# A change to a kernel

A Trainium2 kernel in raw Bass. Each change is traced through the code before it is run; then its result is given, and at the end why.

## The inputs

From the reference program:

~~~python
D_MODEL = 1024
BATCH = 1
SEQ = 512
DEPTH = 2
PLE_DIM = 256
ROPE_THETA = 500000.0
MAX_POS_OFFSET = 4096
A_HEAD_DIM = 64
A_HEADS = D_MODEL // (2 * A_HEAD_DIM)
A_ROT = A_HEAD_DIM // 4
A_PATTERNS = ((128, 1), (512, 4), (2048, 16))
B_HEADS = D_MODEL // 128
B_Q_LORA = 3 * D_MODEL // 8
B_KV_LORA = D_MODEL // 4
B_NOPE = 64
B_ROPE = 32
B_V = 64
C_HEAD_DIM = 64
C_HEADS = D_MODEL // (2 * C_HEAD_DIM)
C_ROT = C_HEAD_DIM // 4
D_FF = 256 * math.ceil(8 * D_MODEL / 3 / 256)
CONV_WIDTH = 3
Q_BLOCK = 128
LN_EPS = 1e-5
RMS_EPS = 1e-6
NEG_INF = -1e30
N_AB = (DEPTH + 1) // 2
N_C = DEPTH // 2
ALPHA = (2 * DEPTH) ** 0.25
BETA = (8 * DEPTH) ** -0.25
A_WIDTH = A_HEADS * A_HEAD_DIM
AB_IN = 3 * A_WIDTH + B_Q_LORA + B_KV_LORA + B_ROPE
AB_MIX = A_WIDTH + B_HEADS * B_V
C_QK = C_HEADS * 2 * C_HEAD_DIM
C_MIX = C_HEADS * 2 * C_HEAD_DIM
N_BRANCH = 4
BRANCH_WIDTH = D_MODEL // N_BRANCH
HEAD_DIM = 64
NSA_HEADS = BRANCH_WIDTH // HEAD_DIM
NSA_CMP_LEN = 32
def setup_inputs(seed=0):
    out = dict(first_inputs(seed))
    for name, value in second_inputs(seed + 1).items():
        if name != "x":
            out[name + "_2"] = value
    return out
def setup_inputs(seed=0):
    import zlib
    import numpy as np
    out = dict(_drawn_inputs(seed))
    spreads = {}
    factors = {'ab_q_norm': 8.0,
     'ab_kv_norm': 8.0,
     'c_subln': 8.0,
     'ffn_conv_b': 7.645,
     'cmp_pos_2': 5.358,
     'cmp_b1_2': 21.996,
     'cmp_b2_2': 8.0}
    for name, (base, spread) in spreads.items():
        noise = np.random.default_rng([zlib.crc32(name.encode()), seed]).standard_normal(out[name].shape)
        drawn = base * np.exp(spread * noise) if base else spread * noise
        out[name] = __import__('jax').numpy.asarray(drawn.astype(out[name].dtype))
    for name, factor in factors.items():
        out[name] = (out[name] * factor).astype(out[name].dtype)
    return out
~~~

## The kernel

This version passes the check below. Parts that the changes do not touch are left out, as marked.

~~~python
import math
from contextlib import ExitStack
import numpy as np
import concourse.bass as bass
from concourse import mybir
F32 = mybir.dt.float32
F32R = mybir.dt.float32r
BF16 = mybir.dt.bfloat16
I32 = mybir.dt.int32
ALU = mybir.AluOpType
ACT = mybir.ActivationFunctionType
AX_X = mybir.AxisListType.X
P = 128
S = 512
D = 1024
KD = D // P
ST = S // P
DEPTH = 2
HD = 64
A_HEADS = 8
B_HEADS, B_NOPE, B_ROPE, B_QK = 8, 64, 32, 96
Q_LORA, KV_LORA = 384, 256
C_HEADS = 8
FF = 256 * math.ceil(8 * D / 3 / 256)
KF = FF // P
# ... lines 26 to 29 left out
ROPE_THETA, MASK = 500000.0, -1e30
N_BRANCH, BW = 4, 256
CMP_N, CMP_LEN, CMP_STRIDE = 32, 32, 16
PAD = 16
RING = 2
BLK = 1024
KB = 256
class Tally:
    def __init__(self, keys=()):
        self.value = {}
        for key in keys:
            self.add(key)
    def add(self, key):
        assert key not in self.value, key
# ... lines 44 to 46 left out
C_ORDER = [t + 8 * part for t in range(C_HEADS) for part in range(2)]
# ... lines 48 to 54 stand in the diff
            keys += [("vC", i) for i in range(8)] + [("qkC", t) for t in C_ORDER]
        keys += [("mixout", layer, n) for n in range(KD)]
        keys += [("pleproj", layer, 0)]
        for f in range(KF):
            keys += [("gate", layer, f), ("up", layer, f)]
# ... lines 60 to 68 stand in the diff
            keys += [("merge", layer, n, i) for i in range(N_BRANCH)] + [("branch", layer, n)]
        keys += [("out2", layer, n) for n in range(KD)]
    return keys
BLOCKS = block_plan()
AT = {key: n for n, key in enumerate(BLOCKS)}
COLS = {}
# ... lines 75 to 81 left out
    COLS[_name] = _at
    _at += _width
NCOLS = _at
# ... lines 85 to 91 stand in the diff
    _at += _width
NTABS = _at
def _tile(w):
    k, n = w.shape
# ... lines 96 to 101 stand in the diff
    made = np.zeros((len(BLOCKS), P, BLK), np.float32)
    split2 = np.cumsum([256, 384, 12, 256, 768, 768, 4, 1024, 4096])
    def put(n, w):
        made[n, :, :w.shape[1]] = w
    for n, key in enumerate(BLOCKS):
        kind, at = key[0], key[1:]
        if kind == "vA":
            put(n, _tile(w_in[256 * at[0]:256 * at[0] + 256, 1024:1536]))
        elif kind == "qkA":
# ... lines 111 to 120 stand in the diff
            put(n, np.concatenate([_tile(v.reshape(Q_LORA, P)) for v in tiles[2 * at[0]:2 * at[0] + 2]], 1))
# ... lines 122 to 133 left out
        elif kind in ("gate", "up"):
# ... lines 135 to 138 left out
        elif kind == "plegate":
# ... lines 140 to 161 stand in the diff
            elif kind == "kskw":
# ... lines 163 to 182 left out
def column_pack(a):
    made = np.zeros((P, NCOLS), np.float32)
    def put(name, v):
        made[:, COLS[name]:COLS[name] + v.shape[1]] = v
# ... lines 187 to 195 left out
    for row in range(4):
# ... lines 197 to 203 left out
    for name, rot, width in (("inv_a", HD // 4, HD), ("inv_b", B_ROPE, B_ROPE)):
        inv = (np.float32(1.0) / np.float32(ROPE_THETA) ** (np.arange(0, rot, 2, dtype=np.float32) / np.float32(rot)))
        col = np.zeros(P, np.float32)
# ... lines 207 to 212 left out
        for row, of_q, of_k in ((0, (1, 0, 0), (0, 0, 1)), (1, (0, 1, 0), (0, 0, 1)), (2, (0, 0, 1), (-1, 0, 0)),
                                (3, (0, 0, 1), (0, -1, 0))):
# ... lines 215 to 218 left out
def table_pack():
    made = np.zeros((P, NTABS), np.float32)
    def put(name, v):
# ... lines 222 to 227 stand in the diff
        side = window // (2 * dilation)
        count += ((i - j) % dilation == 0) & (np.abs(i - j) <= side * dilation)
    log_count = np.where(count > 0, np.log(np.maximum(count, 1)), MASK).astype(np.float32)
# ... lines 231 to 233 left out
    full = np.zeros(P, np.float32)
# ... lines 235 to 253 left out
    made = np.zeros((P, DEPTH, 320), np.float32)
# ... lines 255 to 260 left out
def host_layout(a):
# ... lines 262 to 264 left out
    return {
# ... lines 266 to 268 left out
        "positions": c(np.broadcast_to(a["positions"], (P, S))),
# ... lines 270 to 275 stand in the diff
    }
# ... lines 277 to 279 left out
    for layer in range(DEPTH):
# ... lines 281 to 293 left out
    for layer in range(DEPTH):
# ... lines 295 to 297 left out
ROPE_AT = {key: n for n, key in enumerate(ROPES)}
# ... lines 299 to 312 left out
PLE_BANK, GATE_BANK = (4, 6, 0, 1), (5, 7, 2, 3)
SQUARES_ODD = 6
C_AHEAD = 5
C_LATER = C_ORDER[C_AHEAD:]
# ... lines 317 to 323 stand in the diff
    with ctx:
        def sb(name, shape, dt=F32):
            return ctx.enter_context(nc.sbuf_tensor(name, shape, dt))
        def sem(name):
            return ctx.enter_context(nc.semaphore(name))
        REGION = 134
# ... lines 330 to 335 stand in the diff
        cols = sb("cols", [P, NCOLS])
# ... lines 337 to 361 left out
        banks = ctx.enter_context(nc.psum_tensor("bank", [P, 8, S], F32))
        psum = [banks[:, i, :] for i in range(8)]
        def place(kb, *shape):
            at, n = int(kb * KB), int(np.prod(shape))
            assert at + n <= REGION * KB
            v = region[:, at:at + n]
            if len(shape) == 2:
                return v.rearrange("p (a b) -> p a b", a=shape[0])
            if len(shape) == 3:
                return v.rearrange("p (a b c) -> p a b c", a=shape[0], b=shape[1])
            if len(shape) == 4:
                return v.rearrange("p (a b c d) -> p a b c d", a=shape[0], b=shape[1], c=shape[2])
            return v
# ... lines 375 to 381 left out
        def col(name, i=0, rows=slice(0, P)):
            return cols[rows, COLS[name] + i:COLS[name] + i + 1]
        LATE_KB = REGION - (NTABS - TABS["cos2"]) / KB
        late = place(LATE_KB, NTABS - TABS["cos2"])
        def tab(name, width):
            if TABS[name] >= TABS["cos2"]:
                return late[:, TABS[name] - TABS["cos2"]:TABS[name] - TABS["cos2"] + width]
            return tabs[:, TABS[name]:TABS[name] + width]
        ident, ones = tab("ident", P), tab("ones", P)
# ... lines 391 to 396 left out
        mix = place(48, KD, S)
# ... lines 398 to 402 left out
        kpe = place(132, S)
        lat_square = z[:, 1:6, :]
        lat = mix[:, 3:8, :]
# ... lines 406 to 409 left out
        q_rope = place(124, 2, S)
# ... lines 411 to 416 stand in the diff
        square = place(112, KD, S)
# ... lines 418 to 426 left out
        gained = parts("gained", 80, KD, S)
# ... lines 428 to 431 left out
        first_p_parts = parts("first_p_weights", 64, BLK)
# ... lines 433 to 439 stand in the diff
        v_s = place(80, ST, HD)
# ... lines 441 to 459 left out
        for key, hi, lo in (("fq0", 72, rope_at), ("fq1", 74, rope_at + 4 * S), ("fk0", 76, std_at),
                            ("fk1", 78, region_at + 1024 * 108)):
# ... lines 462 to 467 left out
        full = [sem(f"slot{i}_full") for i in range(RING)]
        split_hi, split_ready = sem("split_hi"), sem("split_ready")
        hi_ready, parts_ready = sem("hi_ready"), sem("parts_ready")
        x_in = [sem(f"x_in{i}") for i in range(len(X_PIECES))]
        first_in, first_upper = sem("first_in"), sem("first_upper")
# ... lines 473 to 479 stand in the diff
        link_dve, link_act = sem("link_dve"), sem("link_act")
# ... lines 481 to 488 left out
        turned, pt_stored, weighed, attended = sem("turned"), sem("pt_stored"), sem("weighed"), sem("attended")
# ... lines 490 to 498 left out
        conv_mid2 = sem("conv_mid2")
# ... lines 500 to 505 stand in the diff
        constants_bf = sem("constants_bf")
        stored, prepared, spread = sem("stored"), sem("prepared"), sem("spread")
        hid_turned = sem("hid_turned")
# ... lines 509 to 513 left out
        T = {}
# ... lines 515 to 546 left out
        for layer in range(DEPTH):
            keys = [("mix", layer, n) for n in range(KD)] + [("p", layer)] + [("ln", 2 * layer, n) for n in range(KD)]
            keys += [("ln", 2 * layer + 1, n) for n in range(KD)]
            keys += [("x", 1, n) for n in range(KD if layer == 0 else 0)]
# ... lines 551 to 557 stand in the diff
        T["second"] = Tally([(key, layer) for layer in range(DEPTH) for key in SECOND_UPPER])
        T["stored"], T["prepared"] = Tally(), Tally()
        for layer in range(DEPTH):
# ... lines 561 to 591 left out
        def done(key):
            return AT[key] + 1
# ... lines 594 to 629 left out
        def _(pe):
            def half_of(n, h):
                pe.wait_ge(split_ready, 2 * n + (h + 1))
            def arrived(key, h=0):
                half_of(AT[key], h)
                return both(w_parts, np.s_[:, AT[key] % RING, :])
            def passes(bank, lhs, rhs, start, stop):
                pe.matmul(bank, lhs[0], rhs[0], start=start, stop=False, skip_group_check=True)
                pe.matmul(bank, lhs[0], rhs[1], start=False, stop=False, skip_group_check=True)
                return pe.matmul(bank, lhs[1], rhs[0], start=False, stop=stop, skip_group_check=True)
            def cols_of(pair, lo, n):
                return pair[0][:, lo:lo + n], pair[1][:, lo:lo + n]
            def project(key, bank, rhs, ready=None, halfway=None):
                w = arrived(key)
                for k in range(KD):
                    if k == KD // 2:
                        mm.then_inc(half_done, 1)
                        if halfway:
                            halfway()
                        arrived(key, 1)
                    if ready:
# ... lines 651 to 656 stand in the diff
                w = arrived(key, h)
                for k in range(h * KD // 2, (h + 1) * KD // 2):
                    mm = passes(bank, cols_of(w, k * P, P), rhs(k), k == 0, k == KD - 1)
                mm.then_inc((half_done, block_done)[h], 1)
# ... lines 661 to 1014 left out
            def mixer_a():
# ... lines 1016 to 1021 left out
                for n in range(5):
                    if n < 4:
                        pe.wait_ge(v_stored, T["v"][("A", n)])
# ... lines 1025 to 1039 stand in the diff
                    elif t == 1:
                        pe.wait_ge(rope_freed, ROPE_AT[("kpe",)] + 1)
                    else:
# ... lines 1043 to 1048 stand in the diff
                pe.wait_ge(parts_ready, T["parts"][("lat", 4)])
# ... lines 1050 to 1141 left out
            def sum_rms(i):
                pe.wait_ge(squares_summed, i + 1)
                mm = pe.matmul(psum[7][:], ones, early_sum, start=True, stop=False, skip_group_check=True)
                for n in range(EARLY_RMS[i], KD):
# ... lines 1146 to 1172 stand in the diff
                    mm = pe.transpose(psum[6][:, i * P:i * P + P], gate_sig[:, i * P:i * P + P], ident)
                mm.then_inc(spread, 1)
                pe.wait_ge(prepared, T["prepared"][("vsvw", layer)])
# ... lines 1176 to 1197 left out
            def project_second(layer):
                stored_at = lambda key: pe.wait_ge(stored, T["stored"][(key, layer)])
                prepared_at = lambda key: pe.wait_ge(prepared, T["prepared"][(key, layer)])
                rhs = moved
                unscaled = lambda k: both(gained, np.s_[:, k, :])
                if layer:
                    pe.wait_ge(x_next, KD * layer - KD + 5)
                else:
# ... lines 1206 to 1213 stand in the diff
                prepared_at("small")
                project(("nq", layer, 1), psum[1][:], rhs)
# ... lines 1216 to 1231 stand in the diff
                lo = layer * 320
# ... lines 1233 to 1376 left out
        def _(act):
# ... lines 1378 to 1417 left out
            def attention_c(units):
# ... lines 1419 to 1457 left out
                finish(units[-1])
# ... lines 1459 to 1464 stand in the diff
            def setup():
                load_x(act, 0)
                load_x(act, 1)
                def first_block_upper(s, h):
                    at = slice(h * BLK // 2, (h + 1) * BLK // 2)
                    act.wait_ge(first_in if (s, h) == (0, 0) else full[s], 16)
                    act.activation(w_parts[0][:, s, at], ring[:, s, at], ACT.Copy).then_inc(first_upper, 1)
                for n in range(KD):
# ... lines 1473 to 1475 left out
                    upper(("x", 0, n), moving[0][:, n, :], x[:, n, :])
# ... lines 1477 to 1482 stand in the diff
                act.dma_start(cmp_pos[:, :], dram["cmp_pos"]).then_inc(later_in, 16)
                act.dma_start(b2v[:, :], dram["b2v"]).then_inc(later_in, 16)
# ... lines 1485 to 1493 left out
            def mixer_a():
                act.wait_ge(constants_bf, 3)
                for n in range(5):
                    act.wait_ge(block_done, done(("lat", n)))
# ... lines 1498 to 1503 stand in the diff
                for h in range(B_HEADS):
                    act.wait_ge(block_done, done(("qup", 1 + h // 4)))
                    bank = psum[2 + h // 2 if h < 4 else 4 + h // 2]
                    act.activation(q_b[0:B_NOPE, h, :], bank[HD * (h % 2):HD * (h % 2) + HD, :], ACT.Copy,
                                   scale=B_QK ** -0.5).then_inc(qb_stored, 1)
                act.wait_ge(block_done, done(("kvk", 0)))
# ... lines 1510 to 1629 left out
            def gain(i, n):
# ... lines 1631 to 1634 left out
                if i < DEPTH:
                    act.activation(gained[0][:, n, :], x[:, n, :], ACT.Copy,
                                   scale=col("norm2_g", KD * i + n)).then_inc(hi_ready, 1)
                act.activation(z[:, n, :], x[:, n, :], ACT.Square).then_inc(squared, 1)
            def rms(i):
# ... lines 1640 to 1647 stand in the diff
                for n in range(KD - 1):
                    gain(DEPTH, n)
                act.activation(table_in[:, 1:2], col("eps_rms"), ACT.Sqrt)
                for h, tokens in enumerate(TOKENS):
                    act.wait_ge(last_added, h + 1)
                    act.activation(z[:, KD - 1, tokens], x[:, KD - 1, tokens], ACT.Square).then_inc(last_squared, 1)
# ... lines 1654 to 1664 stand in the diff
                at = lambda key: act.wait_ge(block_done, done(key))
                def upper_second(key, src, scale=1.0):
                    if key[0] == "n":
                        act.wait_ge(roped, ROPE_AT[(key, layer)] + 1)
                    act.activation(second_parts[key][0][:, :], src, ACT.Copy, scale=scale).then_inc(second_upper, 1)
# ... lines 1670 to 1688 stand in the diff
                for c, v in ((0, v_s), (1, v_w)):
                    store(v, psum[7][:].rearrange("p (t c d) -> p t c d", t=ST, c=2)[:, :, c, :])
# ... lines 1691 to 1710 stand in the diff
                store(hid_v, hidden[:, CMP_N:2 * CMP_N].unsqueeze(1).broadcast_to([P, 4, CMP_N]), ACT.Silu,
# ... lines 1712 to 1715 left out
                act.activation(kc, psum[7][:, 0:CMP_N], ACT.Identity, bias=col("cmp_b2k", layer)).then_inc(kc_raw, 1)
# ... lines 1717 to 1726 left out
                for g in range(4):
                    act.wait_ge(spread, 6 * layer + g + 3)
# ... lines 1729 to 1741 stand in the diff
                        t = n // 3 - 1
                        act.wait_ge(block_done, done(("sgate", layer, t)))
                        store(sg_raw[t], psum[7][:])
                attention([u for u in UNITS if len(u) == 3 and u[1] == layer], causal=True, between=gate_raw)
            def merge(layer):
# ... lines 1747 to 1773 left out
        def _(dve):
# ... lines 1775 to 1865 left out
            def setup():
# ... lines 1867 to 1901 left out
                dve.tensor_copy(ident_bf[:], ident).then_inc(constants_bf, 1)
                dve.tensor_copy(tri_bf[:], masks_in[:, S:S + P]).then_inc(constants_bf, 1)
# ... lines 1904 to 1910 stand in the diff
                for t in range(7):
                    scale = HD ** -0.5 if t < 4 else 1.0
                    dve.wait_ge(block_done, done(("qkA", t)))
# ... lines 1914 to 1941 left out
                def split(n):
                    dve.wait_ge(block_done, done(("qup", 2) if n < 3 else ("kvv", 0)))
                    dve.wait_ge(attended, GROUP_AT[("A" if n < 4 else "B", n % 4)] + 1)
                    split_here(("mix", 0, n), n, mix[:, n, :])
# ... lines 1946 to 1954 left out
                    def split(n=n):
                        if n == 0:
                            dve.wait_ge(block_done, done(("qkA", 7)))
                            dve.wait_ge(normed, T["normed"][("lat", 4)])
                        split_here(("lat", n), n, lat[:, n, :])
# ... lines 1960 to 2248 left out
                dve.scalar_tensor_tensor(out=lo, in0=x[:, n, :], scalar=col("norm2_g", KD * i + n), in1=hi.bitcast(F32),
                                         op0=ALU.mult, op1=ALU.subtract).then_inc(parts_ready, 1)
# ... lines 2251 to 2257 left out
            def rms(i):
                name, lo = ("norm2_g", KD * i) if i < DEPTH else ("final_g", 0)
                scaled_tiles = [(z[:, n, :] if i == DEPTH else psum[4 + n % 3][:], x[:, n, :]) for n in range(KD)]
                if i == DEPTH:
# ... lines 2262 to 2268 stand in the diff
                    scale_bank("kcvc", kcvc, psum[0])
# ... lines 2270 to 2301 left out
            def project_second(layer):
# ... lines 2303 to 2308 left out
                for j in range(2):
                    ins = dve.tensor_tensor(
                        blocks_x[:, 16 * j:16 * j + 16, 0:CMP_N - 1], by_16[:, :, j:j + CMP_N - 1],
                        pos[:, 16 * j:16 * j + 16].unsqueeze(2).broadcast_to([P, 16, CMP_N - 1]), ALU.add)
                ins.then_inc(prepared, 1)
                dve.wait_ge(late_in, 16)
                cos2, sin2 = tab("cos2", S), tab("sin2", S)
                dve.wait_ge(parts_ready, T["parts"][("h2", layer, KD - 1)])
                keys, summed_keys = ("kskw", layer), psum[4 + ROPE_AT[("kskw", layer)] % 2][:]
                dve.wait_ge(prepared, T["prepared"][("kskw", layer)])
# ... lines 2319 to 2330 stand in the diff
                    dve.scalar_tensor_tensor(out=lo[:, :], in0=src, scalar=scale, in1=hi[:, :].bitcast(F32), op0=ALU.mult,
                                             op1=ALU.subtract).then_inc(second_split, 1)
                def free_queries(t):
                    dve.wait_ge(block_done, done(("nq", layer, t)))
# ... lines 2335 to 2337 left out
                def lower_keys(key, c):
# ... lines 2339 to 2341 left out
                    for rows in (slice(0, HD), slice(HD, P)):
                        ins = dve.tensor_tensor(lo[rows, :], summed_keys[HD * c:HD * c + HD, :],
# ... lines 2344 to 2508 left out
        def _(pool):
            pool.memset(unit[:, :], 1.0).then_inc(unit_set, 1)
            pool.wait_ge(unit_set, 1)
            def split(s, n, used=None, between=None):
                pool.wait_ge(full[s], 16 * (n // RING) + 16 if isinstance(n, int) else used[0])
                for h, spent in enumerate((half_done, block_done)):
                    at = slice(h * BLK // 2, (h + 1) * BLK // 2)
                    if h and between:
                        between()
                    if used:
                        pool.wait_ge(spent, used[1])
                    pool.tensor_tensor(w_parts[0][:, s, at], ring[:, s, at], unit[:, 0:1].broadcast_to([P, BLK // 2]),
                                       ALU.mult).then_inc(split_hi, 1)
                    pool.wait_ge(split_hi, 2 * n + (h + 1))
                    pool.tensor_tensor(w_parts[1][:, s, at], ring[:, s, at], w_parts[0][:, s, at].bitcast(F32),
                                       ALU.subtract).then_inc(split_ready, 1)
# ... lines 2525 to 2571 left out
            def recentre(i, first, last):
                tiles = z_ffn if i % 2 else z
# ... lines 2574 to 2587 stand in the diff
                    split(n % RING, n, (16 * (n // RING) + 16, n - RING + 1))
                whole = max(hi // RING * RING, even)
                if whole > even:
                    split_blocks(even, whole)
                for n in range(whole, hi):
                    split(n % RING, n, (16 * (n // RING) + 16, n - RING + 1))
# ... lines 2594 to 2605 left out
            for layer in range(DEPTH):
# ... lines 2607 to 2617 left out
                split_up_to(at, AT[("plegate", layer, 1)])
# ... lines 2619 to 2629 stand in the diff
    from concourse.bass_utils import run_bass_kernel_spmd
    nc = bacc.Bacc("TRN2", target_bir_lowering=False, num_devices=1)
    arrays = host_layout({k: np.asarray(v) for k, v in inputs.items()})
    dram = {name: nc.dram_tensor("in_" + name, a.shape, mybir.dt.from_np(a.dtype), kind="ExternalInput").ap()
# ... lines 2634 to 2638 left out
~~~

## The check

Each version is built for the chip and then run in the instruction-level simulator with its race detector on. The run must end, and the outputs must be finite and agree with the reference within bounds. A version can fail by a data race, a semaphore race, a deadlock, NaN or inf, wrong values, a read of memory that it has not written, or a refusal by the build. The simulator fills memory that was never written with NaN and refuses most reads of bytes that still belong to an earlier tile. The race detector takes semaphore waits and drains, with what follows from them, as order. Queue order serves between TensorE's matmuls and transposes, except in the row-tile case below; on another engine it does not order a compute instruction's write after an earlier compute instruction's read, whatever the distance. It also counts as data races, when nothing orders them, two engines on one PSUM bank and 32-partition quadrant, reads included; two matmuls from different row tiles of one tiling mode into one bank and quadrant; and two Pool instructions in which different Q7 cores both read or both write the same 16 partitions, the cores being counted from each operand's start partition. A wait on an engine's compute instruction covers its earlier compute instructions. Most reads of SBUF or PSUM bytes last written under another tensor's name are refused, padding included.

## Change 1, to the kernel above

~~~diff
--- before.py
+++ after.py
@@ -48,7 +48,7 @@
 def block_plan():
     keys = []
     keys += [("vA", i) for i in range(4)]
-    keys += [("lat", t) for t in range(5)] + [("kpe", 0)] + [("qkA", t) for t in range(8)]
+    keys += [("lat", t) for t in range(5)] + [("qkA", t) for t in range(8)]
     keys += [("qup", i) for i in range(3)] + [("kvk", 0), ("kvv", 0)]
     for layer in range(DEPTH):
         if layer == 1:
@@ -60,9 +60,8 @@
         keys += [("down", layer, h, i) for h in range(2) for i in range(KF // 2)]
         keys += [("pleproj", layer, 1)] + [("plegate", layer, n) for n in range(KD)]
     for layer in range(DEPTH):
-        keys += [("kcvc", layer), ("small", layer), ("kskw", layer), ("vsvw", layer)]
-        keys += [("nq", layer, 0), ("nq", layer, 1), ("fq", layer, 0), ("w1", layer, 0), ("fq", layer, 1), ("w1", layer, 1)]
-        keys += [("fk", layer, 0), ("w1", layer, 2), ("fk", layer, 1), ("w1", layer, 3)]
+        keys += [("kcvc", layer), ("kskw", layer), ("vsvw", layer)]
+        keys += [(kind, layer, t) for kind in ("nq", "fq", "fk") for t in range(2)]
         keys += [("pool", layer, t) for t in range(2)] + [("fv", layer, t) for t in range(2)]
         keys += [("conv", layer, t) for t in range(6)] + [("sgate", layer, t) for t in range(8)]
         for n in range(KD):
@@ -85,7 +84,7 @@
 TABS = {}
 _at = 0
 for _name, _width in [
-    ("ident", P), ("ones", P), ("log_count", ST * S), ("cmp_bias", S), ("tri", P), ("cos2", S), ("sin2", S),
+    ("ident", P), ("ones", P), ("sum_parts", 32), ("sum_small", P), ("log_count", ST * S), ("cmp_bias", S), ("tri", P), ("cos2", S), ("sin2", S),
     ("cos2c", CMP_N), ("sin2c", CMP_N), ("inv_count", 2 * S), ("cmp_mask", S),
 ]:
     TABS[_name] = _at
@@ -96,6 +95,19 @@
     return w.reshape(k // P, P, n).transpose(1, 0, 2).reshape(P, -1)
 def _column(v):
     return v.reshape(-1, P).T
+def narrow_weights(a):
+    made = np.zeros((P, 1 + DEPTH, 2, 4, 32), np.float32)
+    w = [a["ab_w_in"][0][:, 3 * A_HEADS * HD + Q_LORA + KV_LORA:]]
+    split2 = np.cumsum([256, 384, 12, 256, 768, 768, 4])
+    for layer in range(DEPTH):
+        parts = np.split(a["w_in_2"][layer], split2, axis=1)
+        w.append(np.concatenate([parts[6][:, [0, 2, 1, 3]], parts[2]], 1))
+    for n, v in enumerate(w):
+        made[:, n, :, :, :v.shape[1]] = v.reshape(4, 2, P, -1).transpose(2, 1, 0, 3)
+    return made.reshape(P, -1)
+def compression_weights(a):
+    w = a["cmp_w1_2"].reshape(DEPTH, 2, CMP_LEN, HD, P)
+    return w.transpose(1, 3, 0, 2, 4).reshape(P, -1)
 def weight_stream(a):
     w_in, w_qkv = a["ab_w_in"][0], a["c_w_qkv"][0]
     o3 = 3 * A_HEADS * HD
@@ -111,10 +123,6 @@
             put(n, _tile(w_in[:, P * at[0]:P * at[0] + P]))
         elif kind == "lat":
             put(n, _tile(w_in[:, o3 + P * at[0]:o3 + P * at[0] + P]))
-        elif kind == "kpe":
-            w = np.zeros((D, B_QK), np.float32)
-            w[:, B_NOPE:] = w_in[:, o3 + Q_LORA + KV_LORA:]
-            put(n, _tile(w))
         elif kind == "qup":
             w = a["ab_w_q_up"][0].reshape(Q_LORA, B_HEADS, B_QK)
             tiles = [w[:, 4 * r:4 * r + 4, B_NOPE:] for r in range(2)] + [w[:, 2 * r:2 * r + 2, :B_NOPE] for r in range(4)]
@@ -140,22 +148,14 @@
             put(n, _tile(a["ple_w_gate"][at[0]][:, P * at[1]:P * at[1] + P]))
         elif kind == "pleproj":
             put(n, _tile(a["ple_w_proj"][at[0]][:, S * at[1]:S * at[1] + S]))
-        elif kind == "w1":
-            w = a["cmp_w1_2"][at[0]].reshape(2, CMP_LEN, HD, P)[:, 8 * at[1]:8 * at[1] + 8]
-            put(n, w.transpose(0, 2, 1, 3).reshape(P, BLK))
         elif kind == "branch":
             w = a["w_branch_2"][at[0]][:, :, P * at[1]:P * at[1] + P]
             put(n, _tile(w.reshape(N_BRANCH * BW, P)))
         elif kind == "out2":
             put(n, _tile(a["w_out_2"][at[0]][:, P * at[1]:P * at[1] + P]))
         else:
-            nq, kv, ng, pool, conv, fox, ff, gate, merge = np.split(a["w_in_2"][at[0]], split2[:-1], axis=1)
-            if kind == "small":
-                w = np.zeros((D, P), np.float32)
-                for row in range(4):
-                    w[:, row::32] = ff[:, [0, 2, 1, 3]]
-                w[:, 8:20] = ng
-            elif kind == "kcvc":
+            nq, kv, _, pool, conv, fox, _, gate, merge = np.split(a["w_in_2"][at[0]], split2[:-1], axis=1)
+            if kind == "kcvc":
                 w = kv[:, 0:P]
             elif kind == "vsvw":
                 w = np.concatenate([kv[:, 192:256], kv[:, 320:384]], 1)
@@ -222,6 +222,15 @@
         made[:v.shape[0], TABS[name]:TABS[name] + v.shape[1]] = v
     put("ident", np.eye(P, dtype=np.float32))
     put("ones", np.ones((P, P), np.float32))
+    sum_parts, sum_small = np.zeros((4, 32, 32), np.float32), np.zeros((4, 32, P), np.float32)
+    for r in range(32):
+        sum_parts[:, r, r] = 1.0
+    for h in range(4):
+        sum_small[:, h, 32 * h:32 * h + 4] = 1.0
+    for r in range(12):
+        sum_small[:, 4 + r, 8 + r] = 1.0
+    put("sum_parts", sum_parts.reshape(P, 32))
+    put("sum_small", sum_small.reshape(P, P))
     i, j = np.arange(S)[:, None], np.arange(S)[None, :]
     count = np.zeros((S, S))
     for window, dilation in ((128, 1), (512, 4), (2048, 16)):
@@ -270,6 +279,8 @@
         "columns": column_pack(a),
         "tables": table_pack(),
         "small_w": small_weights(a),
+        "narrow_w": c(narrow_weights(a)),
+        "compress_w": c(compression_weights(a)),
         "cmp_pos": c(cmp_pos),
         "b2v": c(b2v),
         "lam": c(np.broadcast_to(a["c_lambda"].reshape(1, -1), (P, 4 * HD))),
@@ -317,7 +328,6 @@
 C_SINGLE = 2 * len(C_LATER) + 2
 SECOND_UPPER = ("ks", "kw", "fq0", "nq0", "fq1", "nq1", "fk0", "fk1")
 FIRST_P_BANK = (0, 2, 1, 3)
-ROUNDED = 7
 GATE_ORDER = (2, 3, 4, 5, 0, 1, 6, 7)
 def build(nc, dram, out):
     ctx = ExitStack()
@@ -330,6 +340,7 @@
         ring = sb("ring", [P, RING, BLK])
         w_both = sb("w_both", [P, 2, RING, BLK], F32R)
         w_parts = [w_both[:, 0], w_both[:, 1]]
+        narrow = sb("narrow", [P, 2, P])
         x = sb("x", [P, KD, S])
         region_at = nc.sbuf_base
         region = sb("region", [P, REGION * KB])
@@ -411,6 +422,8 @@
         log_count = place(108, ST, S)
         cos_a, sin_a = rope_a[:, 0, :], rope_a[:, 1, :]
         cos_b, sin_b = place(116, S), place(118, S)
+        key_quarters = place(120, S)
+        small_quarters = mix[:, 7, :]
         qk_c = place(64, 8, S)
         mix_c = place(80, KD, S)
         v_c = place(96, ST, KD * P)
@@ -433,7 +446,7 @@
         first_p = [p_in_t[:, 0, :], p_in_t[:, 1, :], place(132, S), rstd[:, 1, :]]
         kcvc = prob[:, 0, :]
         blocks_x = prob[:, 1:3, :].rearrange("p t (l n) -> p (t l) n", n=CMP_N)
-        blocks = nc.alloc_sbuf_tensor_at("blocks", [P, CMP_LEN, 2, 2, CMP_N], F32R, offset=region_at + 32 * 1024)
+        compress_w = place(32, CMP_LEN, P)
         hid_raw = prob[:, 3, 0:2 * P]
         pool_u, pool_a, pool_b = (place(32 + i * 2 * (PAD + S) / KB, 2, PAD + S) for i in range(3))
         nq = place(64, 2, S)
@@ -473,7 +486,6 @@
         hid_hi, hid_parts = sem("hid_hi"), sem("hid_parts")
         later_in, late_in, unit_set = sem("later_in"), sem("late_in"), sem("unit_set")
         half_done, block_done = sem("half_done"), sem("block_done")
-        weights_upper = sem("weights_upper")
         inputs_in = sem("inputs_in")
         sines_half = sem("sines_half")
         setup_dve, setup_act = sem("setup_dve"), sem("setup_act")
@@ -500,6 +512,9 @@
         p_projected, p_kept = sem("p_projected"), sem("p_kept")
         p_loaded, ple_sig, ple_term, x_ple = sem("p_loaded"), sem("ple_sig"), sem("ple_term"), sem("x_ple")
         kpe_spread = sem("kpe_spread")
+        narrow_in, narrow_scaled, narrow_half = sem("narrow_in"), sem("narrow_scaled"), sem("narrow_half")
+        quartered, narrow_done = sem("quartered"), sem("narrow_done")
+        compress_in, compressed = sem("compress_in"), sem("compressed")
         first_values = sem("first_values")
         inverted, p0_scaled, second_factor = sem("inverted"), sem("p0_scaled"), sem("second_factor")
         c_inverse, c_spread = sem("c_inverse"), sem("c_spread")
@@ -551,7 +566,7 @@
             for key in keys:
                 T["parts"].add(key)
         for layer in range(DEPTH):
-            for key in [*[("gained", layer, n) for n in range(KD)], *[("h2", layer, n) for n in range(KD)], ("blocks", layer)]:
+            for key in [*[("gained", layer, n) for n in range(KD)], *[("h2", layer, n) for n in range(KD)]]:
                 T["parts"].add(key)
             for t in GATE_ORDER:
                 T["parts"].add(("branch", layer, t))
@@ -651,6 +666,15 @@
                         pe.wait_ge(parts_ready, T["parts"][ready + (k,)])
                     mm = passes(bank, cols_of(w, k * P, P), rhs(k), k == 0, k == KD - 1)
                 mm.then_inc(block_done, 1)
+            def project_narrow(bank):
+                for h in range(2):
+                    for j in range(4):
+                        mm = pe.matmul(bank[32 * j:32 * j + 32, :], narrow[:, h, 32 * j:32 * j + 32], x[:, 2 * j + h, :],
+                                       start=(h == 0), stop=(h == 1), skip_group_check=True)
+                mm.then_inc(narrow_half, 1)
+            def sum_quarters(n, bank, table, quarters):
+                pe.wait_ge(quartered, n)
+                pe.matmul(bank, table, quarters, start=True, stop=True, skip_group_check=True).then_inc(narrow_done, 1)
             def moved(k):
                 return both(moving, np.s_[:, k, :])
             def project_half(key, bank, rhs, h):
@@ -1025,15 +1049,9 @@
                     else:
                         pe.wait_ge(lat_raw, 1)
                     project(("lat", n), psum[n % 4][:], moved)
-                w = arrived(("kpe", 0))
                 pe.wait_ge(lat_raw, 2)
-                for k in range(KD):
-                    if k == 5:
-                        arrived(("kpe", 0), 1)
-                    mm = passes(psum[1][0:B_QK, :], cols_of(w, k * B_QK, B_QK), moved(k), k == 0, k == KD - 1)
-                    if k == 5:
-                        mm.then_inc(half_done, 1)
-                mm.then_inc(block_done, 1)
+                pe.wait_ge(narrow_in, 16)
+                project_narrow(psum[1])
                 for t in range(7):
                     if t >= 4:
                         pe.wait_ge(rope_freed, ROPE_AT[("qkA", t - 4)] + 1)
@@ -1043,6 +1061,7 @@
                         pe.wait_ge(lat_raw, 5 if t == 0 else t + 1)
                     project(("qkA", t), psum[t % 4][:], moved)
                     if t == 0:
+                        sum_quarters(1, psum[1][B_NOPE:B_QK, :], tab("sum_parts", 32), key_quarters)
                         sum_squares(None, psum[6], 3, lambda n: lat_square[:, n, :], lambda n: ("lat", n))
                         sum_squares(None, psum[7], 2, lambda n: lat_square[:, 3 + n, :], lambda n: ("lat", 3 + n))
             def mixer_b():
@@ -1146,27 +1165,25 @@
                     pe.wait_ge(squared, T["squared"][("rms", i, n)])
                     mm = pe.matmul(psum[7][:], ones, z[:, n, :], start=False, stop=(n == KD - 1), skip_group_check=True)
                 mm.then_inc(summed, 1)
-            def compress(layer, i):
-                if i == 0:
-                    pe.wait_ge(parts_ready, T["parts"][("blocks", layer)])
-                key = ("w1", layer, i)
-                arrived(key)
-                for l in range(8):
-                    if l == 4:
-                        mm.then_inc(half_done, 1)
-                        arrived(key, 1)
-                    at = 8 * i + l
-                    mm = pe.matmul(psum[3][:, 0:2 * P], blocks[:, at].rearrange("p a c n -> p (a c n)"),
-                                   w_both[:, :, AT[key] % RING, l * P:l * P + P], start=(at == 0), stop=(at == CMP_LEN - 1))
-                mm.then_inc(block_done, 1)
+            def compress(layer):
+                pe.wait_ge(prepared, T["prepared"][("blocks", layer)])
+                pe.wait_ge(stored, T["stored"][("gcol", layer)])
+                for l in range(CMP_LEN):
+                    if l % 8 == 0:
+                        pe.wait_ge(compress_in, 64 * layer + 2 * l + 16)
+                    at = slice(32 * (l % 4), 32 * (l % 4) + 32)
+                    for c in range(2):
+                        rows = slice(HD * c, HD * c + HD)
+                        mm = pe.matmul(psum[(3, 6)[c]][at, 0:P], blocks_x[rows, l, :], compress_w[rows, l, :], start=(l < 4),
+                                       stop=(l >= CMP_LEN - 4), skip_group_check=True)
+                mm.then_inc(compressed, 1)
             def turn_hidden(layer):
                 pe.wait_ge(stored, T["stored"][("hidc", layer)])
-                turned = psum[3][:, 2 * P:2 * P + 2 * CMP_N]
-                upper, lower = hid_raw[:, 0:P], hid_raw[:, P:2 * P]
-                pe.matmul(turned, upper, ident[:, 0:2 * CMP_N], start=True, stop=False, skip_group_check=True)
-                pe.matmul(turned, upper, ident[:, 2 * CMP_N:4 * CMP_N], start=False, stop=False, skip_group_check=True)
-                pe.matmul(turned, lower, ident[:, 0:2 * CMP_N], start=False, stop=True,
-                          skip_group_check=True).then_inc(hid_turned, 1)
+                for c in range(2):
+                    mm = pe.matmul(psum[3][:, 2 * P + c * CMP_N:2 * P + c * CMP_N + CMP_N],
+                                   hid_raw[:, c * P:c * P + P], tab("sum_parts", 32), start=True, stop=True,
+                                   skip_group_check=True)
+                mm.then_inc(hid_turned, 1)
             def tokens_first(layer):
                 pe.wait_ge(stored, T["stored"][("gsig", layer)])
                 for i in range(ST):
@@ -1206,8 +1223,10 @@
                     pe.wait_ge(x_ple, KD * DEPTH - KD + 7)
                 project(("kcvc", layer), psum[0][:], unscaled, ready=("gained", layer))
                 sum_rms(layer)
-                project(("small", layer), psum[1][:], unscaled)
+                pe.wait_ge(narrow_scaled, 2 * layer + 2)
+                project_narrow(psum[1])
                 project(("kskw", layer), psum[2][:], unscaled)
+                sum_quarters(layer + 2, psum[1], tab("sum_small", P), small_quarters)
                 project(("vsvw", layer), psum[3][:], unscaled)
                 prepared_at("kcvc")
                 project(("nq", layer, 0), psum[0][:], rhs, ready=("h2", layer))
@@ -1216,16 +1235,13 @@
                 pe.wait_ge(rope_freed, ROPE_AT[("kskw", layer)] + 1)
                 project(("fq", layer, 0), psum[2][:], rhs)
                 tokens_first(layer)
-                compress(layer, 0)
                 pe.wait_ge(rope_freed, ROPE_AT[("nq0", layer)] + 1)
                 project(("fq", layer, 1), psum[0][:], rhs)
-                compress(layer, 1)
                 pe.wait_ge(rope_freed, ROPE_AT[("nq1", layer)] + 1)
                 project(("fk", layer, 0), psum[1][:], rhs)
-                compress(layer, 2)
+                compress(layer)
                 pe.wait_ge(second_split, T["second"][("fq0", layer)])
                 project(("fk", layer, 1), psum[2][:], rhs)
-                compress(layer, 3)
                 pe.wait_ge(second_split, T["second"][("fq1", layer)])
                 project(("pool", layer, 0), psum[0][:], rhs, halfway=lambda: turn_hidden(layer))
                 stored_at("hidk")
@@ -1459,6 +1475,15 @@
                 split_mix(1, range(2, 4))
                 deviation(("C", 1), c_sums[1], P, col("eps_ln"), 1)
                 split_mix(1, range(4, C_HEADS))
+            def load_narrow(n):
+                if n:
+                    act.wait_ge(narrow_half, n)
+                act.dma_start(narrow[:, :, :], dram["narrow_w"][:, 2 * n * P:2 * n * P + 2 * P].rearrange(
+                    "p (h c) -> p h c", h=2)).then_inc(narrow_in, 16)
+            def load_compression(layer, part):
+                at = 8 * (4 * layer + part)
+                act.dma_start(compress_w[:, 8 * part:8 * part + 8, :], dram["compress_w"][:, at * P:at * P + 8 * P].rearrange(
+                    "p (l c) -> p l c", l=8)).then_inc(compress_in, 16)
             def load_p(layer):
                 act.dma_start(p_in_t, dram["p_t"][:, layer * 2 * S:layer * 2 * S + 2 * S].rearrange(
                     "p (t s) -> p t s", t=2)).then_inc(p_loaded, 16)
@@ -1477,6 +1502,7 @@
                 act.nop().then_inc(sig_ready, N_BRANCH)
                 values(range(4), ("vA", 3), lambda i: v_ab[:, i, :], lambda i: psum[i])
                 lo = TABS["log_count"]
+                load_narrow(0)
                 act.dma_start(log_count, dram["tables"][:, lo:lo + ST * S].rearrange("p (q k) -> p q k", q=ST)).then_inc(
                     later_in, 16)
                 act.dma_start(small_w[:, :], dram["small_w"]).then_inc(later_in, 16)
@@ -1498,6 +1524,9 @@
                     act.activation(lat[:, n, :], psum[n % 4][:], ACT.Copy).then_inc(lat_raw, 1)
                     act.wait_ge(lat_raw, n + 1)
                     act.activation(lat_square[:, n, :], lat[:, n, :], ACT.Square).then_inc(squared, 1)
+                act.wait_ge(narrow_half, 1)
+                act.activation(key_quarters, psum[1][:], ACT.Copy).then_inc(quartered, 1)
+                load_narrow(1)
                 deviation(("lat", 0), psum[6], Q_LORA, col("eps_rms"), 0)
                 deviation(("lat", 1), psum[7], KV_LORA, col("eps_rms"), 1)
             def mixer_b():
@@ -1640,8 +1669,13 @@
                 for n in range(KD if i else 0):
                     gain(i, n)
                 deviation(("rms", i), psum[7], D, col("eps_rms"), 0)
-                zero_blocks(0)
+                act.wait_ge(narrow_half, i + 2)
+                act.activation(small_quarters, psum[1][:], ACT.Copy).then_inc(quartered, 1)
+                if i + 1 < DEPTH:
+                    load_narrow(i + 2)
                 for n in range(KD if i < DEPTH else 0):
+                    if n % 2 == 0:
+                        load_compression(i, n // 2)
                     act.wait_ge(normed, T["normed"][("rms", i, n)])
                     upper(("h2", i, n), moving[0][:, n, :], psum[4 + n % 3][:])
             def last_norm():
@@ -1654,11 +1688,6 @@
                     act.wait_ge(last_summed, h + 1)
                     act.activation(std[:, 0, tokens], psum[7 - h][:, 0:S // 2], ACT.Sqrt, bias=col("eps_rms"),
                                    scale=1.0 / D).then_inc(last_rooted, 1)
-            def zero_blocks(c):
-                rows = slice(HD * c, HD * c + HD)
-                for part in range(2):
-                    act.activation(blocks[rows, :, part, 1 - c, :], col("zero", 0, rows).unsqueeze(2).broadcast_to(
-                        [HD, CMP_LEN, CMP_N]), ACT.Copy)
             def store(dst, src, func=ACT.Copy, **more):
                 act.activation(dst, src, func, **more).then_inc(stored, 1)
             def project_second(layer):
@@ -1670,19 +1699,11 @@
                 act.wait_ge(prepared, T["prepared"][("small", layer)])
                 store(gate_sig, mix[:, 4, :], ACT.Sigmoid)
                 store(mix[:, 6, :], mix[:, 4, :], ACT.Identity, bias=col("fox_bias", layer))
-                zero_blocks(1)
-                act.wait_ge(prepared, T["prepared"][("blocks", layer)])
-                for c in range(2):
-                    rows = slice(HD * c, HD * c + HD)
-                    ins = act.activation(blocks[rows, :, 0, c, :], blocks_x[rows], ACT.Copy)
-                ins.then_inc(hi_ready, 1)
                 act.wait_ge(roped, ROPE_AT[("kskw", layer)] + 1)
                 for c, key in enumerate(("ks", "kw")):
                     src = psum[4 + ROPE_AT[("kskw", layer)] % 2][HD * c:HD * c + HD, :]
                     act.activation(second_parts[key][0][0:HD, :], src, ACT.Copy)
                     act.activation(second_parts[key][0][HD:P, :], src, ACT.Copy).then_inc(second_upper, 1)
-                upper_weights(layer, 0)
-                upper_weights(layer, 1)
                 act.wait_ge(spread, 6 * layer + 1)
                 store(gate_col, psum[6].rearrange("p (i n) -> p i n", i=ST)[:, :, 8:20])
                 act.wait_ge(spread, 6 * layer + 2)
@@ -1691,20 +1712,18 @@
                 for t in range(2):
                     at(("fq", layer, t))
                     upper_second(f"fq{t}", psum[2 - 2 * t][:], HD ** -0.5)
-                    upper_weights(layer, 2 + 2 * t)
                     upper_second(f"nq{t}", nq[:, t, :])
-                    upper_weights(layer, 3 + 2 * t)
                 at(("fk", layer, 0))
                 upper_second("fk0", psum[1][:])
-                upper_weights(layer, 6)
                 act.wait_ge(stored, T["stored"][("fl", layer)])
                 link(act.activation(mix[:, 7, :], mix[:, 6, :], ACT.Abs))
                 link(act.activation(mix[:, 7, :], mix[:, 7, :], ACT.Exp, scale=-1.0))
                 store(mix[:, 0, :], mix[:, 7, :], ACT.Ln, bias=ones[:, 0:1])
                 at(("fk", layer, 1))
                 upper_second("fk1", psum[2][:])
-                at(("w1", layer, 3))
-                store(hid_raw, psum[3][:, 0:2 * P])
+                act.wait_ge(compressed, layer + 1)
+                act.activation(hid_raw[:, 0:P], psum[3][:, 0:P], ACT.Copy)
+                store(hid_raw[:, P:2 * P], psum[6][:, 0:P])
                 act.wait_ge(hid_turned, layer + 1)
                 hidden = psum[3][:, 2 * P:2 * P + 2 * CMP_N]
                 store(hid_k, hidden[:, 0:CMP_N], ACT.Silu, bias=col("cmp_b1", 2 * layer))
@@ -1729,13 +1748,6 @@
                     rows = slice(HD * (g % 2), HD * (g % 2) + HD)
                     store(mix[rows, 2 + g // 2, :], psum[4 + g][rows, :],
                           scale=col("pool_scale", 2 * layer + g // 2, rows))
-            def upper_weights(layer, i):
-                n = AT[("w1", layer, 0)] + i
-                act.wait_ge(full[n % RING], 16 * (n // RING) + 16)
-                for h, spent in enumerate((half_done, block_done)):
-                    at = slice(h * BLK // 2, (h + 1) * BLK // 2)
-                    act.wait_ge(spent, n - RING + 1)
-                    act.activation(w_parts[0][:, n % RING, at], ring[:, n % RING, at], ACT.Copy).then_inc(weights_upper, 1)
             def heads_second(layer):
                 def gate_raw(n):
                     if n and n % 3 == 0:
@@ -1904,7 +1916,7 @@
                 dve.tensor_copy(cmp_bias_bf[:], masks_in[:, 0:S]).then_inc(constants_bf, 1)
                 dve.wait_ge(constants_bf, 3)
             def mixer_a():
-                dve.wait_ge(block_done, done(("kpe", 0)))
+                dve.wait_ge(narrow_done, 1)
                 rope_first(("kpe",), psum[1][0:B_QK, :], kpe[0:B_QK, :], cos_b[0:B_QK, :], SWAP_B)
                 rope_second(("kpe",), kpe[0:B_QK, :], sin_b[0:B_QK, :])
                 steps = latent_norms()
@@ -2262,7 +2274,10 @@
                     normalize(("rms", i), scaled_tiles, lambda n: col(name, lo + n), 0)
                     return
                 def scale_bank(key, dst, bank):
-                    dve.wait_ge(block_done, done((key, i)))
+                    if key == "small":
+                        dve.wait_ge(narrow_done, i + 2)
+                    else:
+                        dve.wait_ge(block_done, done((key, i)))
                     dve.tensor_tensor(dst, bank[:], rstd[:, 0, :], ALU.mult).then_inc(prepared, 1)
                 def rstd_in_bank():
                     link(dve.transpose(psum[7][:], inverse_tmp[:, :].unsqueeze(2).broadcast_to([P, S // 32, 32])))
@@ -2319,12 +2334,6 @@
                 rope_first(keys, psum[2][:], mix[:, 5, :], cos2, SWAP_A)
                 rope_sine(keys, summed_keys, sin2, 1.0)
                 dve.tensor_tensor(summed_keys, summed_keys, mix[:, 5, :], ALU.add).then_inc(roped, 1)
-                dve.wait_ge(hi_ready, T["parts"][("blocks", layer)])
-                for c in range(2):
-                    rows = slice(HD * c, HD * c + HD)
-                    ins = dve.tensor_tensor(blocks[rows, :, 1, c, :], blocks_x[rows], blocks[rows, :, 0, c, :].bitcast(F32),
-                                            ALU.subtract)
-                ins.then_inc(parts_ready, 1)
                 def lower_second(key, src, scale=1.0):
                     hi, lo = second_parts[key]
                     dve.wait_ge(second_upper, SECOND_UPPER.index(key) + 1 + len(SECOND_UPPER) * layer)
@@ -2574,14 +2583,13 @@
                 pool.wait_ge(drift_ready, i + 1)
                 for n in range(first, last):
                     pool.tensor_tensor(tiles[:, n, :], tiles[:, n, :], drift, ALU.subtract).then_inc(recentered, 1)
-            def split_rounded(n):
-                layer, s = BLOCKS[n][1], n % RING
+            def scale_narrow(layer):
+                pool.wait_ge(narrow_in, 16 * (layer + 2))
                 for h in range(2):
-                    at = slice(h * BLK // 2, (h + 1) * BLK // 2)
-                    pool.wait_ge(weights_upper, 2 * ROUNDED * layer + 2 * (n - AT[("w1", layer, 0)]) + h + 1)
-                    pool.nop().then_inc(split_hi, 1)
-                    pool.tensor_tensor(w_parts[1][:, s, at], ring[:, s, at], w_parts[0][:, s, at].bitcast(F32),
-                                       ALU.subtract).then_inc(split_ready, 1)
+                    g = COLS["norm2_g"] + KD * layer + h
+                    part = narrow[:, h, :].rearrange("p (j c) -> p j c", j=4)
+                    pool.tensor_tensor(part, part, cols[:, g:g + 7:2].unsqueeze(2).broadcast_to([P, 4, 32]),
+                                       ALU.mult).then_inc(narrow_scaled, 1)
             def split_up_to(lo, hi):
                 even = min(-(-lo // RING) * RING, hi)
                 for n in range(lo, even):
@@ -2619,11 +2627,9 @@
                 recentre_odd(2 * layer + 1)
                 at = AT[("plegate", layer, 2)]
             for layer in range(DEPTH):
-                n = AT[("w1", layer, 0)]
-                split_up_to(at, n)
-                for i in range(ROUNDED):
-                    split_rounded(n + i)
-                at = n + ROUNDED
+                scale_narrow(layer)
+                split_up_to(at, AT[("sgate", layer, 0)])
+                at = AT[("sgate", layer, 0)]
             split_up_to(at, len(BLOCKS))
 def kernel(**inputs):
     import concourse.bacc as bacc
~~~

### Trace

1. The diff in order.
- `block_plan` drops `kpe`, `small` and every `w1`.
- `TABS` gains `sum_parts` (32) and `sum_small` (128).
- The host adds `narrow_w` and `compress_w`.
- SBUF gains `narrow` [128,2,128], `key_quarters` at KB 120 and `small_quarters` = `mix[:,7]`. `compress_w` at KB 32 replaces `blocks`.
- `weights_upper` goes. `narrow_in`, `narrow_scaled`, `narrow_half`, `quartered`, `narrow_done`, `compress_in` and `compressed` come.
- PE gains `project_narrow`, `sum_quarters` and a new `compress` (banks 3 and 6), and `turn_hidden` is rewritten.
- ACT gains the DMA loads and quarter copies and loses `zero_blocks` and `upper_weights`.
- DVE waits `narrow_done` and loses the block split.
- Pool swaps `split_rounded` for `scale_narrow`.

2. Narrow layout. `v.reshape(4, 2, P, -1).transpose(2, 1, 0, 3)` puts row tile 2j+h at `[p,h,j,:]`. PE pairs `narrow[:, h, 32j:32j+32]` with `x[:, 2j+h, :]`, so for j=0,h=0 tile 0, for j=1,h=1 tile 3, and for j=3,h=1 tile 7. Widths are 32 for kpe and 4+12=16 for the others. The four outputs sit in separate quadrants, each with `start` at h=0 only. They are column tiles over full rows, so there is no row-tile clash. Correct.

3. Gains. `cols[:, g:g+7:2]` with g = base+8·layer+h gives gains h, h+2, h+4, h+6, which match j=0..3. This equals `gained` contracted with unscaled weights. Both Pool operands are SBUF, which is legal.

4. Summing tables. `sum_parts` adds rows r, 32+r, 64+r and 96+r. In `sum_small`, h=1 goes to columns 32..35. The old code placed `ff[:, [0,2,1,3]]` at `row::32`, the same places. Gates 4+r go to 8+r, the old 8:20. The values agree. The allocation of `tabs` is in left-out lines.

5. Does `psum[1]` race in mixer A? PE waits `lat_raw` 2 before the narrow product. ACT waits `narrow_half` 1, copies, and raises `quartered` to 1. PE waits for that before overwriting rows 64:96, and DVE waits `narrow_done` 1. Then qkA 1 waits `rope_freed`. Rows 0:64 now hold finite partial sums instead of zeros. The printed lines show no consumer of `kpe[0:64]` beyond the rope; the spread lines are left out.

6. Reuse of `narrow`. Load 0 gives 16. Load 1 follows `narrow_half` 1 and gives 32. Pool layer 0 waits 32 and raises `narrow_scaled` to 2, which PE waits for. `narrow_half` becomes 2, load 2 gives 48, Pool layer 1 waits 48, and PE waits 4. Each load follows the preceding read, so the counts are unambiguous.

7. Could this deadlock? Pool's `scale_narrow(1)` comes after splits up to `sgate` of layer 0. Load 2 is issued in `rms(0)`, earlier than that need. In `rms`, ACT waits `narrow_half` i+2. PE reaches it after `sum_rms` and the Pool scale, neither of which needs that copy. `quartered` runs 1,2,3 against waits 1,2,3, and `narrow_done` likewise. ACT reaches `compressed` after fk1, which PE issues after `compress`. No cycle appears.

8. Ring order. The plan is kcvc, kskw, vsvw, nq0, nq1, fq0, fq1, fk0, fk1, pool. PE projects them in that order, and each of them still raises both `half_done` and `block_done`. The removed ACT conversion belonged only to w1 and its neighbours, and Pool now splits those blocks whole. Closed by the matching order.

9. Compression operands. K=64, M=32, N=128. Rows 0:64 write bank 3 and rows 64:128 bank 6, so the row tiles never share a bank. l=0..3 starts the four quadrants, l=17 accumulates in quadrant 1, and l=28..31 stops them. Bank 3 was released by `prepared` vsvw in `tokens_first`. Bank 6 is guarded by `stored` gcol; further users of bank 6 in left-out lines cannot be judged. The turned products sum four block rows per n and give [128,32] each; the second `start` clears bits only, not the first's data.

10. Region of `compress_w`. 32·128·4 = 16384 bytes, exactly where `blocks` stood (32·2·2·32·4). The first DMA is issued where `zero_blocks(0)` was, after `deviation`. The `pool_u` area is reused only after PE has passed `compress`. No overlap fault is shown.

11. Which increments can meet the `compress_in` waits? ACT in `rms(0)`:
`if n % 2 == 0: load_compression(i, n // 2)`
issues four DMAs at n=0,2,4,6, each `.then_inc(compress_in, 16)`. Between them stand only `normed` waits and activations, and nothing waits `compress_in` before the next issue. PE waits `64 * layer + 2 * l + 16`: 16 at l=0, 32 at l=8, 48 at l=16, 64 at l=24. At l=0 all four transfers may be in flight. The Trainium skill (DMA: Bandwidth & Descriptors) says completion is not FIFO per issuing engine, and that two in-flight DMAs on one semaphore let a wait pass on the later one's increments while the earlier has not landed.

12. Does another wait close it? `prepared` blocks comes from DVE and `stored` gcol from ACT compute; neither waits on these DMAs. The delay until fk0 is time, not order. So 16 can be met by part 1, 2 or 3 while `compress_w[:, 0:8]` is unlanded. The total of 64 is sound, but the three intermediate counts are not. Layer 1 repeats it with 80, 96 and 112. `x_in` per piece, `full` per slot and the separate `first_in` show the kernel elsewhere giving in-flight loads their own semaphores.

13. Weighing. Layout, ring counts, PSUM banks and narrow handshakes hold in the printed lines. The one fault found is the partial wait on `compress_in`: different increments can satisfy it, with an unordered DMA write against PE's read behind it. Landed data would be right numerically, so the race detector is the likely first to object, naming the semaphore. If the detector counts DMAs of one queue as ordered, the version could pass. The forecast is a semaphore race.

Verdict before the run: it fails with a semaphore race (chance of passing: 36 in 100).

### Result

The version failed with a semaphore race.

~~~text
SemaphoreRace: PE (I-5629) waits for semaphore $185 compress_in >= 16, which can be met by Activation (I-11346) (incremented it to 16) and also by Activation (I-11361) (incremented it to 64): on hardware the wait may pass after either.
~~~

## Trying a fix

Steps 11 and 12 found it: PE's l=0 wait `compress_in >= 16` is the message's wait, and its Activation increments to 16 and 64 are likely layer 0's parts 0 and 3. Waiting once for `64 * layer + 64` requires all four loads, without another semaphore.

~~~diff
--- before.py
+++ after.py
@@ -1169,7 +1169,6 @@
                 pe.wait_ge(prepared, T["prepared"][("blocks", layer)])
                 pe.wait_ge(stored, T["stored"][("gcol", layer)])
+                pe.wait_ge(compress_in, 64 * layer + 64)
                 for l in range(CMP_LEN):
-                    if l % 8 == 0:
-                        pe.wait_ge(compress_in, 64 * layer + 2 * l + 16)
                     at = slice(32 * (l % 4), 32 * (l % 4) + 32)
                     for c in range(2):
~~~

At layer 0 only four loads precede the wait, so 64 needs every one; layer 1's loads follow ACT's wait on `compressed` 1, hence PE's wait, and 128 needs all eight. No count, space or deadlock edge is added: the loads never wait on `compress`. The remaining risk is a hidden second fault, chiefly DMA writes into KB 32 to 48, whose earlier users are partly left out, or bank 6. Chance of passing: 80 in 100.

The patched version passed the check.

The patched version passed, which confirms that the staged waits were the fault; it was not run on a chip. The patch cures it, giving up the overlap in which the first products could start before the later parts land. The forecast's "the loads never wait on `compress`" is too wide: layer 1's loads follow ACT's wait on `compressed` 1, raised by layer 0's `compress`. The order of ACT's calls, by which layer 1's loads follow that wait, and the risks named for KB 32 to 48 and bank 6 rest on lines that are partly left out.

## Why change 1 failed

The deciding rule is in the Trainium skill (DMA: Bandwidth & Descriptors): while several DMAs in flight share one semaphore, a count short of their total does not tell which has landed. Before the change the w1 blocks came through `ring`, with a `full` semaphore for each slot. A chip could read stale `compress_w` rows, though the loads are issued well before the product; a chip was not run.

The trace in hindsight. The verdict was right. Steps 11 and 12 decided it, and both hold: the loads share one count, and neither `prepared` nor `stored` covers them. The message confirms this for the first wait of layer 0; the layer 1 waits of 80, 96 and 112 are not in the message.

Step 9's claim that bank 3 was released by `prepared` vsvw holds: in the printed lines of `project_second` the last product put into bank 3 before `compress` is vsvw, and `tokens_first` waits for `prepared` vsvw; the rest of `tokens_first` and the DVE line that reads bank 3 are left out.

Steps 4, 5 and 9 leaned on left-out lines for `tabs`, the `kpe` consumers and bank 6. The patched version keeps all three, so the check found no fault there.

To carry over. When loads are split into pieces that share one semaphore, check whether any wait asks for less than the total of all the DMAs that can be in flight; such an intermediate count does not say which piece has landed, unless the loads that it leaves out are ordered after the wait or after the increments that it counts.
